# A change to a kernel

A Trainium2 kernel in raw Bass for eight cores. Each change is traced through the code before it is run; then its result is given, and at the end why.

## The inputs

From the reference program:

~~~python
D_MODEL = 1024
BATCH = 1
SEQ = 128
DEPTH = 1
DEC_BATCH = 1
DEC_SEQ = 2048
PAST_LEN = 256
GRID_W = 64
CHUNK = 128
D_A = 1024
H_A = 4
DH_A = D_A // H_A
D_B = 1024
G_B = 4
DG_B = D_B // G_B
N_IF = 2 * 2 * H_A
N_IN = 5 * D_A + N_IF + 3 * D_B + 2 * D_MODEL
EPS = 1e-6
kernel_name = "hybrid_mlstm_gmlp_diffusion_step"
_drawn_inputs = setup_inputs
def setup_inputs(seed: int = 0) -> dict:
    key = jax.random.key(seed)
    ks = jax.random.split(key, 20)
    nrm = lambda k, shape, s: jax.random.normal(k, shape, jnp.float32) * s
    f_bias = jnp.linspace(3.0, 6.0, H_A, dtype=jnp.float32)
    b_if = jnp.stack([nrm(ks[9], (DEPTH, 2, H_A), 0.1),
                      f_bias + nrm(ks[10], (DEPTH, 2, H_A), 0.1)], axis=2)
    return {
        "x_prompt": nrm(ks[0], (BATCH, SEQ, D_MODEL), 1.0),
        "x_sample": nrm(ks[1], (DEC_BATCH, DEC_SEQ, D_MODEL), 1.0),
        "c": nrm(ks[2], (DEC_BATCH, D_MODEL), 1.0),
        "state_C": nrm(ks[3], (DEC_BATCH, DEPTH, 2, H_A, DH_A, DH_A), 0.5),
        "state_n": nrm(ks[4], (DEC_BATCH, DEPTH, 2, H_A, DH_A), 0.5),
        "state_m": nrm(ks[5], (DEC_BATCH, DEPTH, 2, H_A), 1.0),
        "c_ctx": nrm(ks[6], (D_MODEL,), 1.0),
        "norm_g": 1.0 + nrm(ks[7], (DEPTH, D_MODEL), 0.02),
        "w_ada": nrm(ks[8], (DEPTH, D_MODEL, 3 * D_MODEL), 0.5 * D_MODEL ** -0.5),
        "b_ada": nrm(ks[11], (DEPTH, 3 * D_MODEL), 0.02),
        "w_in": nrm(ks[12], (DEPTH, D_MODEL, N_IN), D_MODEL ** -0.5),
        "b_if": b_if,
        "g_sgu": 1.0 + nrm(ks[13], (DEPTH, D_B), 0.02),
        "w_s": nrm(ks[14], (DEPTH, G_B, CHUNK, CHUNK), CHUNK ** -0.5),
        "b_s": 1.0 + nrm(ks[15], (DEPTH, G_B, CHUNK), 0.1),
        "w_proj_a": nrm(ks[16], (DEPTH, D_A, D_MODEL), D_A ** -0.5),
        "w_proj_b": nrm(ks[17], (DEPTH, D_B, D_MODEL), D_B ** -0.5),
        "w_out": nrm(ks[18], (DEPTH, D_MODEL, D_MODEL), D_MODEL ** -0.5),
        "norm_f": 1.0 + nrm(ks[19], (D_MODEL,), 0.02),
    }
def setup_inputs(seed=0):
    import zlib
    import numpy as np
    out = dict(_drawn_inputs(seed))
    spreads = {}
    factors = {'state_C': 8.0,
     'state_n': 4.378,
     'state_m': 6.591,
     'g_sgu': 8.0,
     'b_s': 4.942,
     'norm_f': 2.84}
    for name, (base, spread) in spreads.items():
        noise = np.random.default_rng([zlib.crc32(name.encode()), seed]).standard_normal(out[name].shape)
        drawn = base * np.exp(spread * noise) if base else spread * noise
        out[name] = __import__('jax').numpy.asarray(drawn.astype(out[name].dtype))
    for name, factor in factors.items():
        out[name] = (out[name] * factor).astype(out[name].dtype)
    return out
~~~

## The kernel

This version passes the check below. Parts that the changes do not touch are left out, as marked.

~~~python
from contextlib import ExitStack
import numpy as np
import concourse.bass as bass
from concourse import mybir
F32 = mybir.dt.float32
F32R = mybir.dt.float32r
ALU = mybir.AluOpType
ACT = mybir.ActivationFunctionType
AX = mybir.AxisListType
CORES = 8
P = 128
D = 1024
KT = D // P
H = 4
DH = D // H
DV = DH + 2
DE = DH + 1
HT = DH // P
N_IF = 4 * H
LAT = 16
OWNC = LAT // CORES
OWN = OWNC * P
CTXO = P // CORES
TOK = CTXO + OWN
REM = LAT - OWNC
NCH = 1 + OWNC + REM
HO = TOK + P
NU = 2 + REM // 2
PAIRS = KT // 2
PER_PAIR = 4
MOD_UNITS = PAIRS * PER_PAIR
# ... lines 32 to 39 left out
MOD_LATE = 12
UNIT = 1024
# ... lines 42 to 44 left out
        self.kind, self.j, self.g, self.units, self.i, self.p = kind, j, g, units, i, i % 2
def make_steps():
    steps, unit = [], 0
# ... lines 48 to 54 stand in the diff
        units = list(range(unit, unit + n))
        unit += n
# ... lines 57 to 59 left out
STEPS, UNITS = make_steps()
FIRST = {}
for _s in STEPS:
    FIRST.setdefault(_s.kind, _s.i)
GROUPS = REM // 2
LATE = FIRST["vb"]
LAST_KV = LATE - 1
# ... lines 67 to 75 left out
def spills_before(slot, n):
    return sum(m < n and at == slot for m, (_, at) in SPILL.items())
# ... lines 78 to 97 stand in the diff
                  ("rolemask", 2 * REM * H), ("cmask", 2 * CTXO), ("cupto", 2 * CTXO), ("pair_if", N_IF), ("b_if", N_IF), ("m0", 2 * H),
                  ("g_sgu", KT), ("norm_f", KT)):
    CONST[_name] = (_at, _at + _n)
    _at += _n
N_CONST = _at
N_FIRST = CONST["norm_g"][1]
def build(nc):
    def given(name, shape):
        return nc.dram_tensor(name, shape, F32, kind="ExternalInput").ap()
    def result(name, shape):
# ... lines 108 to 114 stand in the diff
    x_rem = given("x_rem", [REM, P, KT, P])
    c_cols = given("c_cols", [P, KT, 2])
    consts = given("consts", [P, N_CONST])
# ... lines 118 to 122 left out
    state0 = given("state0", [H, P, 2, HT, DE])
    y_out = result("y_out", [P, KT, TOK])
# ... lines 125 to 131 stand in the diff
        return top.enter_context(nc.semaphore(name))
    def sb(stack, name, shape, dt=F32):
        return stack.enter_context(nc.sbuf_tensor(name, shape, dt))
    with top:
        def same_place(stack, *tensors):
            made = []
            for name, shape, dt in tensors[:-1]:
                with nc.sbuf_tensor(name, shape, dt) as t:
# ... lines 140 to 143 left out
        cst = sb(top, "cst", [P, N_CONST])
        hown_raw, hown = zip(*(raw_and_part(top, f"hown{r}", [P, KT, HO]) for r in range(2)))
# ... lines 146 to 159 stand in the diff
        X = sb(top, "X", [P, 2, NCH, H])
        EX = sb(top, "EX", [P, 2 * REM * H + 4 * H])
# ... lines 162 to 170 left out
        ident, ones, pair_if, sum_parts = (const(n) for n in ("ident", "ones", "pair_if", "sum_parts"))
# ... lines 172 to 175 left out
        b_ada, norm_g, g_sgu, norm_f = (const(n) for n in ("b_ada", "norm_g", "g_sgu", "norm_f"))
# ... lines 177 to 180 left out
        with ExitStack() as st:
            x0 = sb(st, "x0", [P, KT, TOK])[:, :, :]
# ... lines 183 to 186 left out
            wif = sb(st, "wif", [P, KT, N_IF])[:, :, :]
# ... lines 188 to 190 left out
            mod_a = sb(st, "mod_a", [P, MOD_LATE, UNIT])
        hrem_raw, hrem = zip(*(raw_and_part(early, f"hrem{r}", [P, REM, KT, P]) for r in range(2)))
# ... lines 193 to 199 stand in the diff
            stage = [t[:, :, :] for t in stage_t]
        with ExitStack() as st:
            GS = sb(st, "GS", [P, NCH, 2, 2, H])
            AB = sb(st, "AB", [P, 2, NCH, H])
            TM, SI, WD = (sb(st, n, [P, 2, REM, H])[:, :, :, :] for n in ("TM", "SI", "WD"))
            GS, AB = GS[:, :, :, :, :], AB[:, :, :, :]
        state = [sb(early, f"run_state{s}", [P, 2, HT, DE])[:, :, :, :] for s in range(2)]
# ... lines 207 to 212 stand in the diff
        vN = sb(late, "vN", [P, OWNC + 1, H, DE])
        qT = sb(late, "qT", [P, KT, TOK])
        Sh = [sb(late, f"Sh{s}", [P, 2, HT, DE]) for s in range(2)]
        gateA, yahi = raw_and_part(late, "yahi", [P, KT, TOK])
        yT, uz, yblo = same_place(late, ("yT", [P, KT, TOK], F32), ("uz", [P, KT, TOK], F32), ("yblo", [P, KT, TOK], F32R))
        mg_sum, mglo = raw_and_part(late, "mglo", [P, KT, TOK])
        ga_ring = [sb(late, f"ga_ring{s}", [P, 2, TOK]) for s in range(2)]
        haT, yalo = raw_and_part(late, "yalo", [P, KT, TOK])
        ybhi, mghi, vb = same_place(late, ("ybhi", [P, KT, TOK], F32R), ("mghi", [P, KT, TOK], F32R), ("vb", [P, OWNC + 1, D], F32))
# ... lines 222 to 230 left out
        qs = sb(late, "qs", [P, 2, HT, OWN])
# ... lines 232 to 243 left out
        cB = sb(late, "cB", [P, 2 * H, CTXO])
        cem = sb(late, "cem", [P, 2 * H, CTXO])
# ... lines 246 to 258 stand in the diff
        side2 = top.enter_context(nc.psum_tensor("side2", [P, 512], F32))
# ... lines 260 to 274 stand in the diff
            sem(n) for n in ("sq_done", "tree_step", "tree_done", "ss_done", "ms_done", "pow_done", "diag_done", "bcast_done", "xhat_done",
                             "h32_done", "hhi_done", "h_ready", "half_made"))
        first_sq, first_tree, pair32, pair_hi, pair_ready = (sem(n) for n in ("first_sq", "first_tree", "pair32", "pair_hi", "pair_ready"))
        stage_act, stage_dve, rows_full, rows_copied, gates_done = (
            sem(n) for n in ("stage_act", "stage_dve", "rows_full", "rows_copied", "gates_done"))
        spilled = [sem(f"spilled{s}") for s in range(3)]
        chain, dve_step = sem("chain"), sem("dve_step")
        kv_done, kv_hi, kv_lo, own_done = sem("kv_done"), sem("kv_hi"), sem("kv_lo"), sem("own_done")
        s_loaded, s_init, s_made = [sem(f"s_loaded{s}") for s in range(2)], sem("s_init"), sem("s_made")
        s_stored = [sem(f"s_stored{s}") for s in range(2)]
        kT_made, v_made, vb_made = sem("kT_made"), sem("v_made"), sem("vb_made")
        late_loaded = {n: sem(f"late_{n}") for n in ("small", "q", "o", "u", "gb", "xown")}
# ... lines 287 to 308 left out
        def w_mod_at(m):
            return mod_a[:, m, :] if m < MOD_LATE else mod_b[:, m - MOD_LATE, :]
# ... lines 311 to 331 left out
        SQUARED_AT, SUMS_AT, ROOTS_AT, SCALED_AT, MODULATED_AT, HIGH_AT, LOW_AT, GATES_AT = ({s: [] for s in range(-1, len(STEPS))} for _ in range(8))
        STEP_OF = [0, 1] + [3 + (u - 2) * 9 // 4 for u in range(2, NU)]
# ... lines 334 to 338 left out
        MODULATED = [(1, 1), (2, 3), (4, 5), (6, 7), (8, 8)]
        HALVES = (range(KT // 2), range(KT // 2, KT))
        for n, (first, last) in enumerate(MODULATED):
            at = STEP_OF[last] + 3
            for half in range(2):
                MODULATED_AT[at + half].append((n, half))
            chunks = [-1] if n == 0 else list(range(2 * (first - 2), 2 * (last - 1)))
# ... lines 346 to 353 stand in the diff
        X_AT = {i: [] for i in range(len(STEPS))}
        for u in range(3, NU):
# ... lines 356 to 381 left out
        with nc.Block() as block:
            @block.sync
            def _(sp):
                def load(n):
                    if BEFORE[n] is not None:
                        sp.wait_ge(w_used, BEFORE[n] + 1)
# ... lines 388 to 394 stand in the diff
                    sp.dma_start(h_raw(1, u)[:, k, :, :], x_rem[2 * (u - 2) + k]).then_inc(x_loaded[2 + u % 2], 16)
                def spill(s):
                    if s.kind not in OUT_TO:
                        return
                    to, slot = SPILL[s.i - FIRST["q"]]
# ... lines 400 to 407 stand in the diff
                load_mod(2)
# ... lines 409 to 412 left out
                sp.dma_start(x1, x_ctx).then_inc(x_loaded[1], 16)
                load(3)
                sp.dma_start(cst[:, N_FIRST:], consts[:, N_FIRST:]).then_inc(more_const_loaded, 16)
# ... lines 416 to 419 left out
                sp.wait_ge(m_used, MOD_UNITS)
# ... lines 421 to 427 left out
                        load_x(u, k)
# ... lines 429 to 441 stand in the diff
                sp.wait_ge(y_stored, 16 * KT // 2)
            @block.gpsimd
            def _(pool):
# ... lines 445 to 447 left out
                nc.gpsimd.memset(csil[:, :, :], 0.0).then_inc(c_zero, 1)
# ... lines 449 to 465 left out
                def power(u):
                    pool.wait_ge(ms_done, u + 1)
                    if u:
                        nc.gpsimd.tensor_tensor(roots(u), roots(u), neghalf[:, 0:1].broadcast_to([P, len(token_tiles(u))]), ALU.pow).then_inc(pow_done, 1)
                        return
                    for t, (lo, hi) in enumerate(token_tiles(u)):
                        w = hi - lo
# ... lines 473 to 480 stand in the diff
                def load_state(h):
# ... lines 482 to 495 left out
                pool.wait_ge(w_used, STEPS[LAST_KV].units[-1] + 1)
# ... lines 497 to 501 left out
                def after(step):
                    pool.wait_ge(w_used, STEPS[LATE + step].units[-1] + 1)
                small = late_loaded["small"]
                for place, source in ((sel_raw[:, :, :], select), (wsT[:, :, :], ws_t), (wsC[:, :, :], ws_ctx), (trim[:, :, :], tri)):
# ... lines 506 to 526 stand in the diff
                    pool.dma_start(ga_ring[s][:, :, :], own_d[3][:, 2 * s:2 * s + 2, :]).then_inc(ga_loaded[s], 16)
# ... lines 528 to 533 left out
                pool.dma_start(xown[:, :, :], x_own).then_inc(late_loaded["xown"], 16)
# ... lines 535 to 562 left out
            def _(act):
# ... lines 564 to 630 left out
                def hook(name, arg):
                    if name == "scores":
                        h = arg
                        for d in range(2):
                            act.wait_ge(g_made, 2 * h + d + 1)
                            nc.scalar.activation(sc[:, d, :], Gb[:, d, :], ACT.Exp, bias=MS[:, d * H + h:d * H + h + 1],
                                                 scale=-1.0).then_inc(sc_made, 1)
                        for d in range(2):
                            act.wait_ge(arg_made, 2 * h + d + 1)
                            cut = P if d else 2 * P
                            for c, (lo, hi) in enumerate(((0, cut), (cut, 3 * P))):
                                last = nc.scalar.activation(pr[:, d, lo:hi], pr[:, d, lo:hi], ACT.Exp, bias=X[:, d, 1 + c, h:h + 1])
                            last.then_inc(e_made, 1)
                    elif name == "cscores":
                        act.wait_ge(carg_made, 1)
                        nc.scalar.activation(cP[:, :, :], cP[:, :, :], ACT.Exp).then_inc(ce_made, 1)
                    elif name == "mix" and arg == KT - 1:
                        act.wait_ge(yb32, KT)
                        nc.scalar.activation(ybhi[:, :, :], uz[:, :, :], ACT.Copy).then_inc(yb_hi, 1)
                def high_ya(n):
                    lo, hi = YA_TILES[n]
                    act.wait_ge(ya32, n + 1)
                    nc.scalar.activation(yahi[:, lo:hi, :], haT[:, lo:hi, :], ACT.Copy).then_inc(ya_hi, 1)
                def hooks(i):
                    for name, arg in HOOKS.get(i - 1, []):
# ... lines 656 to 661 stand in the diff
                act.wait_ge(wif_loaded, 16)
                nc.scalar.activation(few_if[0], wif, ACT.Copy).then_inc(wif_hi, 1)
# ... lines 664 to 712 left out
            def _(pe):
                uses = [0] * 4
                def take(b):
                    if uses[b]:
                        pe.wait_ge(side_read[b], uses[b])
                    elif b < 2:
                        pe.wait_ge(s_made, H * GROUPS)
                    elif b == 2:
                        pe.wait_ge(xhat_done, NU)
                    else:
                        pe.wait_ge(chain, 20)
                    uses[b] += 1
                    return side[b]
                def full(inst, b):
# ... lines 727 to 733 stand in the diff
                    for k in range(4):
# ... lines 735 to 756 left out
                def block_products(s, between):
# ... lines 758 to 776 left out
                    elif s.kind in ("v", "vb"):
                        for c in range(OWNC + 1):
                            lo = CTXO + c * P
                            out = b[:, c // 2, (c % 2) * DH:(c % 2 + 1) * DH]
                            for uu, n in enumerate(s.units):
                                pe.wait_ge(w_split, n + 1)
                                for k in range(4):
                                    K = 4 * uu + k
                                    for q, (l, r) in enumerate(PASSES):
                                        last = nc.tensor.matmul(out, hown[l][:, K, lo:lo + P], w_part(r, n)[:, k * DH:(k + 1) * DH],
# ... lines 787 to 792 stand in the diff
                        if s.kind == "pb" and s.j == 0:
# ... lines 794 to 797 left out
                        for uu, n in enumerate(s.units):
# ... lines 799 to 802 left out
                            for f in range(2):
                                for k in range(4):
                                    K = 4 * uu + k
# ... lines 806 to 837 left out
                    last.then_inc(bcast_done, 1)
# ... lines 839 to 863 stand in the diff
                    n = s.j * GROUPS + s.g
                    if n == 0:
                        pe.wait_ge(xhat_done, NU)
                        pe.wait_ge(rows_copied, len(GROUPED))
# ... lines 868 to 877 left out
                def hook(name, arg):
# ... lines 879 to 944 left out
                    elif name == "cheads":
                        pe.wait_ge(cps_made, 1)
                        out = take(3)
                        for k in range(KT):
# ... lines 949 to 954 stand in the diff
                            last = nc.tensor.transpose(out[:, a * P:(a + 1) * P], kT[:, HT * arg + a, OWN:NK], ident)
                        full(last, 3)
                    elif name == "cstate":
                        pe.wait_ge(kec_made, 2 * arg + 2)
# ... lines 959 to 1057 left out
            def _(dve):
                uses = [0] * 4
                chained = 0
                def then(inst):
                    nonlocal chained
                    chained += 1
                    inst.then_inc(dve_step, 1)
                    dve.wait_ge(dve_step, chained)
# ... lines 1066 to 1068 left out
                def filled(b):
                    uses[b] += 1
                    dve.wait_ge(side_full[b], uses[b])
                    return side[b]
# ... lines 1073 to 1130 left out
                def low_pair(j):
                    two = slice(2 * j, 2 * j + 2)
                    dve.wait_ge(pair_hi, j + 1)
                    nc.vector.tensor_tensor(hown[1][:, two, 0:TOK], hown_raw[1][:, two, 0:TOK], hown[0][:, two, 0:TOK].bitcast(F32),
# ... lines 1135 to 1140 stand in the diff
                    two = slice(2 * s.j, 2 * s.j + 2)
                    if s.kind in ("z", "zb"):
                        n = s.i - FIRST["q"]
                        dve.wait_ge(z_sig, sum(t.kind in ("z", "zb") for t in FIRST_PART[:n + 1]))
                        dve.wait_ge(*block_read(STEPS[s.i - 1]))
# ... lines 1146 to 1274 left out
                def own_maxima():
# ... lines 1276 to 1280 left out
                    for d in range(2):
                        to, of = CM[:, d, :], rows[0:H, d * OWN:(d + 1) * OWN]
                        if d:
                            to, of = to[:, ::-1], of[:, ::-1]
                        last = nc.vector.tensor_tensor_scan(to, zrow[:, :], of, LOWEST, ALU.add, ALU.max)
# ... lines 1286 to 1292 stand in the diff
                        nc.vector.tensor_tensor(cB[:, d * H:(d + 1) * H, :], LF[:, d, 0, :].unsqueeze(2).broadcast_to([P, H, CTXO]),
                                                cupto[:, d, :].unsqueeze(1).broadcast_to([P, H, CTXO]), ALU.mult)
# ... lines 1295 to 1298 left out
                def own_stabilisers():
                    cols = filled(3)[:, 0:2 * OWNC * H].rearrange("p (d c h) -> p d c h", d=2, h=H)
                    for d in range(2):
# ... lines 1302 to 1311 stand in the diff
                    got = filled(3)
                    flat = cem[:, :, :].rearrange("p d t -> p (d t)")
                    then(nc.vector.tensor_copy(cG[:, :, :].rearrange("p d t -> p (d t)"), got[:, 0:P]))
                    nc.vector.tensor_tensor(flat, cG[:, :, :].rearrange("p d t -> p (d t)"), got[:, P:2 * P], ALU.add).then_inc(cem_arg, 1)
                    dve.wait_ge(cem_arg, 1)
                    dve.sem_inc(side_read[3], 1)
# ... lines 1318 to 1326 left out
                def hook(name, arg):
# ... lines 1328 to 1402 left out
                    elif name == "cden":
# ... lines 1404 to 1408 left out
                        nc.vector.tensor_tensor(flat, flat, got, ALU.max).then_inc(side_read[3], 1)
                        dve.wait_ge(side_read[3], uses[3])
                        then(nc.vector.reciprocal(flat, flat))
                        then(nc.vector.tensor_tensor(cP[:, :, :], cP[:, :, :], cden[:, :, :], ALU.mult))
                        nc.vector.tensor_tensor(cps[:, :, :], cP[:, 0:H, :], cP[:, H:2 * H, :], ALU.add).then_inc(cps_made, 1)
                    elif name == "cheads":
# ... lines 1415 to 1420 stand in the diff
                            nc.vector.tensor_scalar(kec[:, d, :], got[:, 0:DH], EXc[:, d * H + arg:d * H + arg + 1], None,
                                                    ALU.mult).then_inc(kec_made, 1)
                        dve.wait_ge(kec_made, 2 * arg + 2)
                        dve.sem_inc(side_read[3], 1)
                    elif name == "cstate":
                        for b in range(4):
                            nc.vector.tensor_copy(Sh[arg % 2][:, b // 2, b % 2, :], filled(b)[:, 0:DE]).then_inc(side_read[b], 1)
# ... lines 1428 to 1448 stand in the diff
                    dve.wait_ge(ya_hi, n + 1)
                    nc.vector.tensor_tensor(yalo[:, lo:hi, :], haT[:, lo:hi, :], yahi[:, lo:hi, :].bitcast(F32), ALU.subtract).then_inc(ya_made, 1)
                then(nc.vector.memset(rdiag0[:, 0:P - 2 * N_IF], 0.0))
# ... lines 1452 to 1459 stand in the diff
                take_rows(0)
# ... lines 1461 to 1464 left out
                take_rows(1)
# ... lines 1466 to 1472 stand in the diff
                split(0)
# ... lines 1474 to 1482 left out
                for s in STEPS:
# ... lines 1484 to 1490 left out
                    for n in GATES_AT[i - 1] if i else []:
                        w = GROUPED[n][1] * P
# ... lines 1493 to 1499 stand in the diff
                        chain_sums()
# ... lines 1501 to 1506 left out
                    if i == LATE + 2:
                        own_maxima()
                        dve.wait_ge(late_loaded["small"], 16 * 5)
                        nc.vector.tensor_copy(sel[:, :, :], sel_raw[:, :, :]).then_inc(cm_parts, 1)
                    if i == LATE + 3:
# ... lines 1512 to 1518 stand in the diff
                        for c in range(OWNC):
# ... lines 1520 to 1527 left out
                    for k, n in enumerate(ahead(s)):
                        split(n)
# ... lines 1530 to 1546 stand in the diff
                    last = nc.vector.tensor_scalar(vss[0:hi - lo, 0, t:t + 1], side[Y_BANKS[t]][0:hi - lo, 0:1], 1.0 / D, EPS, ALU.mult, ALU.add)
# ... lines 1548 to 1558 left out
def tiles(w, lo, n):
    return w[:, lo:lo + n].reshape(KT, P, n).transpose(1, 0, 2)
# ... lines 1561 to 1563 left out
    at = lo + (np.array(order)[:, None] * DH + np.arange(DH)).ravel()
    return np.take(w, at, axis=axis)
# ... lines 1566 to 1575 left out
            t = np.concatenate([tiles(mine["kT"], s.j * DH, DH), tiles(mine["v"], s.j * DH, DH)], axis=2)
# ... lines 1577 to 1583 left out
def lay_mod(w_ada):
    out = np.empty((MOD_UNITS, P, UNIT), np.float32)
    for j in range(PAIRS):
        t = np.concatenate([tiles(w_ada, j * DH, DH), tiles(w_ada, D + j * DH, DH)], axis=2)
        for uu in range(PER_PAIR):
            half, e = uu % 2, uu // 2
# ... lines 1590 to 1596 stand in the diff
    return cols[:, order]
# ... lines 1598 to 1602 left out
    before = np.arange(REM) < core * OWNC
# ... lines 1604 to 1632 left out
    st = np.concatenate([sC, f(state_n)[0, 0][..., None]], axis=3).reshape(2, H, HT, P, DE)
# ... lines 1634 to 1636 left out
    in_maps, units = [], {}
    for core in range(CORES):
        order = head_order(core)
# ... lines 1640 to 1669 left out
~~~

## The check

Each version is built for the chip and then run in the instruction-level simulator with its race detector on. The run must end, and the outputs must be finite and agree with the reference within bounds. A version can fail by a data race, a semaphore race, a deadlock, NaN or inf, wrong values, a read of memory that it has not written, or a refusal by the build. The simulator fills memory that was never written with NaN and refuses most reads of bytes that still belong to an earlier tile.

## Change 1, to the kernel above

~~~diff
--- before.py
+++ after.py
@@ -48,7 +48,8 @@
     order = [("q", j) for j in range(4)]
     order += [(k, j) for j in range(4) for k in ("o", "z")] + [(k, j) for j in range(4) for k in ("u", "zb")]
     order += [(k, j) for k in ("ga", "gb") for j in range(4)] + [("kv", h) for h in range(H)]
-    order += [("vb", j) for j in range(4)] + [(k, j) for j in range(4) for k in ("kT", "v")]
+    order += [("vb", j) for j in range(4)]
+    order += [("kT", 0), ("v", 0), ("kT", 1), ("v", 1), ("kT", 2), ("kT", 3), ("v", 2), ("v", 3)]
     order += [(k, j) for k in ("pb", "pa", "out") for j in range(4)]
     for kind, j in order:
         n = 4 if kind == "kv" else 2
@@ -78,20 +79,19 @@
 def staged_before(n, by_act):
     return sum((s.kind in BY_ACT) == by_act for s in FIRST_PART[:n])
 HOOKS = {i: [] for i in range(len(STEPS) + 1)}
+MID = {LATE + 5: [("mix", k) for k in range(4)]}
 for _at, _name, _arg in [
-        (5, "scores", 0), (6, "mix", 0), (6, "mix", 1), (6, "mix", 2), (6, "mix", 3), (6, "heads", 0),
-        (7, "mix", 4), (7, "mix", 5), (7, "mix", 6), (7, "mix", 7), (7, "turn", 0), (7, "scores", 1), (8, "heads", 1),
-        (9, "turn", 1), (9, "scores", 2), (10, "heads", 2), (11, "turn", 2), (11, "cscores", 0), (11, "scores", 3),
-        (12, "heads", 3), (13, "cden", 0), (13, "turn", 3), (14, "cheads", 0), (15, "ckeys", 0), (16, "cstate", 0)]:
+        (5, "mix", 4), (5, "mix", 5), (5, "mix", 6), (5, "mix", 7), (6, "scores", 0), (7, "heads", 0), (8, "turn", 0), (8, "scores", 1), (9, "heads", 1),
+        (10, "turn", 1), (10, "scores", 2), (10, "cscores", 0), (11, "heads", 2), (12, "turn", 2), (12, "scores", 3), (12, "cden", 0),
+        (13, "heads", 3), (14, "turn", 3), (14, "cheads", 0), (15, "ckeys", 0), (16, "cstate", 0)]:
     HOOKS[LATE + _at].append((_name, _arg))
+HOOKS[LAST_KV - 2].append(("gate_half", 0))
+HOOKS[LAST_KV - 1].append(("gate_half", 1))
+HOOKS[LAST_KV].append(("gate_turn", 0))
 Y_TILES = ((0, P), (P, 2 * P), (2 * P, TOK))
 Y_BANKS = (2, 0, 1)
 YA_AFTER = (("cheads", 0),)
 YA_TILES = ((0, 8),)
-GATE_DOTS = {1: [0, 1], 2: [2], 3: [3, 4], 4: [5, 6], 5: [7]}
-LATE_UNIT = STEPS[LATE].units[0]
-GATE_LOADS = {LATE_UNIT + 4: [0, 1], LATE_UNIT + 5: [2, 3], LATE_UNIT + 9: [4], LATE_UNIT + 10: [5], LATE_UNIT + 11: [6], LATE_UNIT + 12: [7]}
-GATE_BUFS = 4
 CONST = {}
 _at = 0
 for _name, _n in (("ident", P), ("ones", P), ("sum_parts", 2), ("b_ada", 3 * KT), ("norm_g", KT), ("upto", 2 * P), ("role", 2 * REM * H),
@@ -108,7 +108,7 @@
         return nc.dram_tensor(name, shape, F32, kind="ExternalOutput").ap()
     w_units = given("w_units", [UNITS, P, UNIT])
     w_mod = given("w_mod", [MOD_UNITS, P, UNIT])
-    w_gate = given("w_gate", [KT, P, D])
+    w_gate = given("w_gate", [4, P, 2 * UNIT])
     w_if = given("w_if", [P, KT, N_IF])
     x_own = given("x_own", [P, KT, TOK])
     x_ctx = given("x_ctx", [P, KT, P])
@@ -125,7 +125,6 @@
     state_out = result("state_out", [P, 2, HT, DE])
     m_out = result("m_out", [1, 2 * H])
     own_d = nc.dram_tensor("own_d", [len(OUT_TO), P, KT, TOK], F32, kind="Internal").ap()
-    csil_d = nc.dram_tensor("csil_d", [P, KT, 2], F32, kind="Internal").ap()
     state_d = nc.dram_tensor("state_d", [H, P, 2, HT, DE], F32, kind="Internal").ap()
     top = ExitStack()
     def sem(name):
@@ -146,14 +145,16 @@
         whi = sb(top, "whi", [P, RING - 1, UNIT], F32R)
         wraw, wlo = raw_and_part(top, "wlo", [P, RING - 1, UNIT])
         cT, csig = (sb(top, n, [P, KT, 2]) for n in ("cT", "csig"))
+        csil = sb(top, "csil", [P, KT, 32])
         C0 = KT * 2 * N_IF
         few = sb(top, "few", [P, C0 - 2 * N_IF + P], F32R)
         few_if = [few[:, 0:C0].rearrange("p (k r n) -> p k r n", k=KT, r=2)[:, :, r, :] for r in range(2)]
+        wif_wide = sb(top, "wif_wide", [P, KT, 2 * N_IF])
         modT = sb(top, "modT", [P, 3 * KT, 2])
         modA = sb(top, "modA", [P, KT, 2])
         rcol = sb(top, "rcol", [P, 4 + 3])
         neghalf = sb(top, "neghalf", [P, 1])
-        with nc.sbuf_tensor("if_rows", [2 * N_IF, 4 * P], F32) as if_rows:
+        with nc.sbuf_tensor("if_rows", [P, 4 * P], F32) as if_rows:
             pass
         LF = sb(top, "LF", [P, 2, NCH, H])
         BT = sb(top, "BT", [P, 2, 2, NCH, H])
@@ -193,7 +194,6 @@
         SLOTS = 3
         with ExitStack() as st:
             rdiag = sb(st, "rdiag", [P, 2, 2 * P])
-            csil = sb(st, "csil", [P, KT, 32])
             whi_end = sb(st, "whi_end", [P, UNIT], F32R)
             wraw_end, wlo_end = raw_and_part(st, "wlo_end", [P, UNIT])
             stage_t = [sb(st, f"stage{s}", [P, 2, TOK]) for s in range(3)]
@@ -207,6 +207,8 @@
         kslot = [[sb(early, f"kslot{s}{r}", [P, DH], F32R)[:, :] for r in range(2)] for s in range(SLOTS)]
         vslot = [[sb(early, f"vslot{s}{r}", [P, DV], F32R)[:, :] for r in range(2)] for s in range(SLOTS)]
         early.close()
+        gate_w = [hrem_raw[1 - e][:, 2 * half:2 * half + 2, :, :].rearrange("p c k t -> p (c k t)") for half in range(2) for e in range(2)]
+        gate_rows = hrem_raw[0][:, 4, :, :].rearrange("p k t -> p (k t)")
         late = ExitStack()
         NK = OWN + P
         kT = sb(late, "kT", [P, KT, NK])
@@ -246,13 +248,10 @@
         cden = sb(late, "cden", [P, 2 * H, CTXO])
         cps = sb(late, "cps", [P, H, CTXO])
         yacc = sb(late, "yacc", [P, 2, TOK])
-        zrow = sb(late, "zrow", [H, OWN])
         kec = Gb
+        zrow = qs[0:H, 0, 0, :]
         mixt = yacc[:, 1, :]
         xown = qT
-        gate_w = [t[:, :, :].rearrange("p k t -> p (k t)")[:, b * D:(b + 1) * D] for t in (yT, mg_sum) for b in range(2)]
-        csil_rows = haT[:, :, :].rearrange("p k t -> p (k t)")[:, 0:2 * D].rearrange("p (f j) -> p f j", j=2)
-        products = kT[:, 5:, :].rearrange("p k t -> p (k t)")[:, 0:D]
         late.close()
         blk = [top.enter_context(nc.psum_tensor(f"blk{p}", [P, 2, 512], F32)) for p in range(2)]
         side01 = top.enter_context(nc.psum_tensor("side01", [P, 2, 512], F32))
@@ -260,15 +259,14 @@
         side3 = top.enter_context(nc.psum_tensor("side3", [P, 512], F32))
         side = [side01[:, 0, :], side01[:, 1, :], side2[:, :], side3[:, :]]
         w_loaded = [sem(f"w_loaded{s}") for s in range(RING)]
-        m_loaded = [sem(f"m_loaded{n}") for n in range(MOD_LATE // 2 + MOD_UNITS - MOD_LATE)]
+        m_loaded = [sem(f"m_loaded{n}") for n in range(MOD_UNITS)]
         m_used = sem("m_used")
         w_hi, w_split, w_used = sem("w_hi"), sem("w_split"), sem("w_used")
         side_full = [sem(f"side_full{b}") for b in range(4)]
         side_read = [sem(f"side_read{b}") for b in range(4)]
         const_loaded, more_const_loaded, c_loaded, wif_loaded = sem("const_loaded"), sem("more_const_loaded"), sem("c_loaded"), sem("wif_loaded")
         c_sig, c_zero, c_silu, wif_hi, wif_split = (sem(n) for n in ("c_sig", "c_zero", "c_silu", "wif_hi", "wif_split"))
-        csil_stored, csil_loaded, gate_dots = sem("csil_stored"), sem("csil_loaded"), sem("gate_dots")
-        gate_loaded = [sem(f"gate_loaded{b}") for b in range(GATE_BUFS)]
+        gate_loaded, gate_rows_made = [sem(f"gate_loaded{q}") for q in range(4)], sem("gate_rows_made")
         rows_taken, mod_turned, mod_made = sem("rows_taken"), sem("mod_turned"), sem("mod_made")
         x_loaded = [sem(f"x_loaded{u}") for u in range(4)]
         sq_done, tree_step, tree_done, ss_done, ms_done, pow_done, diag_done, bcast_done, xhat_done, h32_done, hhi_done, h_ready, half_made = (
@@ -346,8 +344,9 @@
             for k, c in enumerate(chunks):
                 HIGH_AT[at + 2 + k // 2].append((n, c))
                 LOW_AT[at + 3 + k // 2].append(c)
-            GATES_AT[at + 4 + (len(chunks) - 1) // 2].append(n)
-            GATES_END = at + 4 + (len(chunks) - 1) // 2 + 1
+            gates_at = at + 2 if n else at + 4
+            GATES_AT[gates_at].append(n)
+            GATES_END = gates_at + 1
         GROUPED = [(0, 3, 1)] + [(3 + at, min(4, REM - at), 1 + min(at + 4, REM)) for at in range(0, REM, 4)]
         CH = GATES_END + 1
         assert CH + 3 <= FIRST["kv"]
@@ -388,7 +387,7 @@
                     sp.dma_start(w_raw(n), w_units[n]).then_inc(w_loaded[SLOT[n]], 16)
                 def load_mod(j):
                     for m in range(PER_PAIR * j, PER_PAIR * (j + 1)):
-                        sp.dma_start(w_mod_at(m), w_mod[m]).then_inc(m_loaded[m // 2 if m < MOD_LATE else m - MOD_LATE // 2], 16)
+                        sp.dma_start(w_mod_at(m), w_mod[m]).then_inc(m_loaded[m], 16)
                 def load_x(u, k):
                     if u >= 4 and k == 0:
                         sp.wait_ge(sq_done, u - 2)
@@ -400,8 +399,6 @@
                     sp.wait_ge(*block_read(s))
                     sp.dma_start(own_d[to][:, 2 * s.j:2 * s.j + 2, :], stage[slot]).then_inc(spilled[slot], 16)
                 sp.dma_start(cT[:, :, :], c_cols).then_inc(c_loaded, 16)
-                sp.dma_start(x0, x_own).then_inc(x_loaded[0], 16)
-                sp.dma_start(cst[:, 0:N_FIRST], consts[:, 0:N_FIRST]).then_inc(const_loaded, 16)
                 load_mod(0)
                 load_mod(1)
                 sp.dma_start(wif, w_if).then_inc(wif_loaded, 16)
@@ -429,13 +426,10 @@
                 spill(STEPS[FIRST["kv"] - 1])
                 for n in range(KV_UNITS + RING - 1, UNITS):
                     load(n)
-                    if n == LATE_UNIT + 4:
-                        sp.wait_ge(csil_stored, 16)
-                        sp.dma_start(csil_rows, csil_d.rearrange("p k j -> (p k) j").unsqueeze(0).broadcast_to([P, D, 2])).then_inc(csil_loaded, 16)
-                    for k in GATE_LOADS.get(n, []):
-                        if k >= GATE_BUFS:
-                            sp.wait_ge(gate_dots, k - GATE_BUFS + 1)
-                        sp.dma_start(gate_w[k % GATE_BUFS], w_gate[k]).then_inc(gate_loaded[k % GATE_BUFS], 16)
+                    if n == STEPS[LATE].units[0]:
+                        for q in range(4):
+                            sp.wait_ge(kv_done, (H - 1) * (GROUPS - 1) + q // 2 + 1)
+                            sp.dma_start(gate_w[q], w_gate[q]).then_inc(gate_loaded[q], 16)
                 for f in range(0, KT, 2):
                     sp.wait_ge(y_scaled, f // 2 + 1)
                     sp.dma_start(y_out[:, f:f + 2, :], yT[:, f:f + 2, :]).then_inc(y_stored, 16)
@@ -473,8 +467,6 @@
                         last = nc.gpsimd.tensor_tensor(roots(u)[0:w, t:t + 1], roots(u)[0:w, t:t + 1], neghalf[0:w, 0:1], ALU.pow)
                     last.then_inc(pow_done, 1)
                 power(0)
-                pool.wait_ge(c_silu, 1)
-                pool.dma_start(csil_d, csig[:, :, :]).then_inc(csil_stored, 16)
                 for u in range(1, NU):
                     tree(u)
                     power(u)
@@ -506,21 +498,19 @@
                     pool.dma_start(place, source).then_inc(small, 16)
                 after(0)
                 pool.dma_start(bsr[:, :, :], b_s).then_inc(small, 16)
+                pool.dma_start(uz[:, :, :], own_d[2]).then_inc(late_loaded["u"], 16)
                 after(1)
                 pool.dma_start(qT[:, :, :], own_d[0]).then_inc(late_loaded["q"], 16)
                 after(2)
                 pool.dma_start(Sh[0][:, :, :, :], state_d[0]).then_inc(sh_loaded[0], 16)
                 after(3)
                 pool.dma_start(Sh[1][:, :, :, :], state_d[1]).then_inc(sh_loaded[1], 16)
-                after(4)
-                pool.dma_start(gateA[:, :, :], own_d[1]).then_inc(late_loaded["o"], 16)
                 pool.wait_ge(vms_done, 1)
                 nc.gpsimd.tensor_tensor(vss[:, 1, :], vss[:, 1, :], neghalf[:, 0:1].broadcast_to([P, OWNC + 1]),
                                         ALU.pow).then_inc(vpow_done, 1)
-                pool.wait_ge(gate_dots, 6)
-                pool.dma_start(uz[:, :, :], own_d[2]).then_inc(late_loaded["u"], 16)
+                after(5)
+                pool.dma_start(gateA[:, :, :], own_d[1]).then_inc(late_loaded["o"], 16)
                 after(7)
-                pool.wait_ge(gate_dots, KT)
                 pool.dma_start(mg_sum[:, :, :], own_d[4]).then_inc(late_loaded["gb"], 16)
                 after(8)
                 for s in range(2):
@@ -656,6 +646,8 @@
                         hook(name, arg)
                         if (name, arg) in YA_AFTER:
                             high_ya(YA_AFTER.index((name, arg)))
+                act.dma_start(x0, x_own).then_inc(x_loaded[0], 16)
+                act.dma_start(cst[:, 0:N_FIRST], consts[:, 0:N_FIRST]).then_inc(const_loaded, 16)
                 act.wait_ge(c_loaded, 16)
                 nc.scalar.activation(csig[:, :, :], cT[:, :, :], ACT.Sigmoid).then_inc(c_sig, 1)
                 square(0)
@@ -727,7 +719,7 @@
                     inst.then_inc(side_full[b], 1)
                 def mod_products(m):
                     j, uu = m // PER_PAIR, m % PER_PAIR
-                    pe.wait_ge(m_loaded[m // 2 if m < MOD_LATE else m - MOD_LATE // 2], 32 if m < MOD_LATE else 16)
+                    pe.wait_ge(m_loaded[m], 16)
                     if uu == 0 and j >= 2:
                         pe.wait_ge(rows_taken, j - 1)
                     half, cols = uu % 2, slice((uu // 2) * DH, (uu // 2 + 1) * DH)
@@ -787,6 +779,9 @@
                                                                 start=(K == 0 and q == 0), stop=(K == KT - 1 and q == 2))
                                 if c == OWNC:
                                     last.then_inc(w_used, 1)
+                            if c == 0:
+                                for name, arg in MID.get(s.i, []):
+                                    hook(name, arg)
                     else:
                         src, lo, hi = {"kT": (hown, CTXO, HO), "pb": ((ybhi, yblo), 0, TOK), "pa": ((yahi, yalo), 0, TOK),
                                        "out": ((mghi, mglo), 0, TOK)}.get(s.kind, (hown, 0, TOK))
@@ -839,25 +834,31 @@
                 def gates(n):
                     first, chunks, units = GROUPED[n]
                     w = chunks * P
-                    pe.wait_ge(h_ready, units)
                     if n == 0:
+                        pe.wait_ge(h_ready, units)
                         pe.wait_ge(wif_split, 1)
                         pe.wait_ge(mod_made, PAIRS)
-                    else:
-                        pe.wait_ge(rows_copied, n)
+                        for K in range(KT):
+                            at = 2 * N_IF * K
+                            for r in (1, 0):
+                                last = nc.tensor.matmul(side[1][:, 0:w], few[:, at:at + P], hown[r][:, K, CTXO:HO],
+                                                        start=(K == 0 and r == 1), stop=(K == KT - 1 and r == 0))
+                        last.then_inc(rows_full, 1)
+                        return
+                    pe.wait_ge(rows_copied, n)
+                    pe.wait_ge(h32_done, 2 * (n + 1))
                     for K in range(KT):
-                        at = 2 * N_IF * K
-                        for r in (1, 0):
-                            src = hown[r][:, K, CTXO:HO] if n == 0 else hrem[r][:, first - 3:first - 3 + chunks, K, :]
-                            last = nc.tensor.matmul(side[1][:, 0:w], few[:, at:at + P], src,
-                                                    start=(K == 0 and r == 1), stop=(K == KT - 1 and r == 0))
+                        q = 32 * (K % 4)
+                        last = nc.tensor.matmul(side[1][q:q + 32, 0:w], wif_wide[:, K, :], hrem_raw[1][:, first - 3:first - 3 + chunks, K, :],
+                                                start=(K < 4), stop=(K >= 4), tile_position=(0, q))
                     last.then_inc(rows_full, 1)
                 def turn_gates(n):
                     first, chunks, _ = GROUPED[n]
                     pe.wait_ge(rows_copied, n + 1)
                     for k in range(chunks):
                         c = (1, 2, 0)[k] if n == 0 else first + k
-                        last = nc.tensor.matmul(side[3][:, c * N_IF:(c + 1) * N_IF], if_rows[:, k * P:(k + 1) * P], pair_if[0:2 * N_IF, :],
+                        parts = P if n else 2 * N_IF
+                        last = nc.tensor.matmul(side[3][:, c * N_IF:(c + 1) * N_IF], if_rows[0:parts, k * P:(k + 1) * P], pair_if[0:parts, :],
                                                 start=True, stop=True)
                     last.then_inc(gates_done, 1)
                 def own_state(s):
@@ -949,6 +950,22 @@
                             last = nc.tensor.matmul(out[:, k * CTXO:(k + 1) * CTXO], vN[:, OWNC, k // HT, (k % HT) * P:(k % HT + 1) * P],
                                                     cps[:, k // HT, :], start=True, stop=True)
                         full(last, 3)
+                    elif name == "gate_half":
+                        for e in range(2):
+                            out = side[2 + e] if arg else take(2 + e)
+                            pe.wait_ge(gate_loaded[2 * arg + e], 16)
+                            for k in range(4):
+                                q = 32 * k
+                                last = nc.tensor.matmul(out[q:q + 32, 0:512], csil[:, 4 * arg + k, :], gate_w[2 * arg + e][:, k * 512:(k + 1) * 512],
+                                                        start=(arg == 0), stop=(arg == 1), tile_position=(0, q))
+                            if arg:
+                                full(last, 2 + e)
+                    elif name == "gate_turn":
+                        pe.wait_ge(gate_rows_made, 2)
+                        out = take(2)
+                        for n in range(KT):
+                            last = nc.tensor.matmul(out[:, 2 * n:2 * n + 2], gate_rows[:, n * P:(n + 1) * P], sum_parts, start=True, stop=True)
+                        full(last, 2)
                     elif name == "ckeys":
                         out = take(3)
                         for a in range(HT):
@@ -1135,6 +1152,8 @@
                                             ALU.subtract).then_inc(pair_ready, 1)
                 def low(c):
                     dve.wait_ge(hhi_done, c + 2)
+                    if c >= 0:
+                        dve.wait_ge(rows_full, c // 4 + 2)
                     nc.vector.tensor_tensor(chunk_part(1, c), chunk_raw(1, c), chunk_part(0, c).bitcast(F32), ALU.subtract).then_inc(h_ready, 1)
                 def evacuate(s):
                     b = blk[s.p]
@@ -1286,7 +1305,7 @@
                     last.then_inc(side_read[3], 1)
                     then(nc.vector.memset(CMs_raw[:, :, :], 0.0))
                     then(nc.vector.tensor_copy(CMs[:, :, :], CMs_raw[:, :, :]))
-                    dve.wait_ge(side_read[3], 1)
+                    dve.wait_ge(side_read[3], uses[3])
                     then(nc.vector.tensor_copy(CMs[0:H, :, :], CM))
                     nc.vector.tensor_tensor(CMs[32:SROWS, :, :], CM, CMs[0:H, :, :].bitcast(F32), ALU.subtract)
                     for d in range(2):
@@ -1302,10 +1321,10 @@
                         last = nc.vector.tensor_tensor(em[:, d, :, :], cols[:, d, :, :],
                                                        MS[:, d * H:(d + 1) * H].unsqueeze(1).broadcast_to([P, OWNC, H]), ALU.max)
                     last.then_inc(side_read[3], 1)
-                    dve.wait_ge(side_read[3], 2)
+                    dve.wait_ge(side_read[3], uses[3])
                     nc.vector.tensor_tensor(em[:, :, :, :], em[:, :, :, :], BT[:, 0, :, 1:1 + OWNC, :], ALU.add).then_inc(em_arg, 1)
                     nc.vector.tensor_reduce(cgm[:, 0:1], filled(2)[:, 0:P], AX.X, ALU.max).then_inc(side_read[2], 1)
-                    dve.wait_ge(side_read[2], 1)
+                    dve.wait_ge(side_read[2], uses[2])
                     then(nc.vector.tensor_scalar(cgm[:, 0:1], cgm[:, 0:1], 0.0, None, ALU.max))
                     nc.vector.tensor_scalar(cdiag[:, :], ident, cgm[:, 0:1], None, ALU.mult).then_inc(cg_made, 1)
                 def context_stabilisers():
@@ -1415,6 +1434,18 @@
                         nc.vector.tensor_tensor(haT[:, :, 0:CTXO], filled(3)[:, 0:KT * CTXO].rearrange("p (k t) -> p k t", k=KT),
                                                 gateA[:, :, 0:CTXO], ALU.mult).then_inc(side_read[3], 1)
                         dve.wait_ge(side_read[3], uses[3])
+                    elif name == "gate_half":
+                        for e in range(2 if arg else 0):
+                            nc.vector.tensor_copy(gate_rows[:, e * 512:(e + 1) * 512], filled(2 + e)).then_inc(gate_rows_made, 1)
+                        if arg:
+                            dve.wait_ge(gate_rows_made, 2)
+                            dve.sem_inc(side_read[2], 1)
+                            dve.sem_inc(side_read[3], 1)
+                    elif name == "gate_turn":
+                        parts = filled(2)[:, 0:2 * KT].rearrange("p (k j) -> p k j", j=2)
+                        nc.vector.tensor_tensor(modT[:, 2 * KT:, :], parts, b_ada[:, 2 * KT:].unsqueeze(2).broadcast_to([P, KT, 2]),
+                                                ALU.add).then_inc(side_read[2], 1)
+                        dve.wait_ge(side_read[2], uses[2])
                     elif name == "ckeys":
                         got = filled(3)
                         for d in range(2):
@@ -1428,21 +1459,6 @@
                         for b in range(4):
                             dve.wait_ge(side_read[b], uses[b])
                         dve.sem_inc(cst_copied, 1)
-                def gate_dot(k):
-                    dve.wait_ge(csil_loaded, 16)
-                    dve.wait_ge(gate_loaded[k % GATE_BUFS], 16 * (k // GATE_BUFS + 1))
-                    col = 2 * KT + k
-                    if k:
-                        dve.wait_ge(gate_dots, k)
-                    for j in range(2):
-                        last = nc.vector.scalar_tensor_tensor(out=gate_w[k % GATE_BUFS] if j else products, in0=gate_w[k % GATE_BUFS], scalar=1.0, in1=csil_rows[:, :, j],
-                                                              op0=ALU.mult, op1=ALU.mult, accum_out=modT[:, col, j:j + 1])
-                    last.then_inc(gate_dots, 1)
-                    if k == KT - 1:
-                        dve.wait_ge(gate_dots, KT)
-                        nc.vector.tensor_tensor(modT[:, 2 * KT:, :], modT[:, 2 * KT:, :], b_ada[:, 2 * KT:].unsqueeze(2).broadcast_to([P, KT, 2]),
-                                                ALU.add).then_inc(gate_dots, 1)
-                        dve.wait_ge(gate_dots, KT + 1)
                 def low_ya(n):
                     lo, hi = YA_TILES[n]
                     dve.sem_inc(ya32, 1)
@@ -1452,8 +1468,7 @@
                 nc.vector.tensor_copy(few[:, C0:], rdiag0[:, 0:P - 2 * N_IF])
                 dve.wait_ge(c_sig, 1)
                 dve.wait_ge(c_zero, 1)
-                then(nc.vector.tensor_tensor(csig[:, :, :], cT[:, :, :], csig[:, :, :], ALU.mult))
-                nc.vector.tensor_copy(csil[:, :, 0:2], csig[:, :, :]).then_inc(c_silu, 1)
+                nc.vector.tensor_tensor(csil[:, :, 0:2], cT[:, :, :], csig[:, :, :], ALU.mult).then_inc(c_silu, 1)
                 first_squares()
                 dve.wait_ge(const_loaded, 16)
                 mean_square(0)
@@ -1466,7 +1481,9 @@
                 low_pair(0)
                 make_mod(1)
                 modulate_pair(1)
+                then(nc.vector.memset(wif_wide[:, :, :], 0.0))
                 dve.wait_ge(wif_hi, 1)
+                nc.vector.tensor_copy(wif_wide[:, :, 0:N_IF], wif)
                 nc.vector.tensor_tensor(few_if[1], wif, few_if[0].bitcast(F32), ALU.subtract).then_inc(wif_split, 1)
                 low_pair(1)
                 take_rows(2)
@@ -1493,7 +1510,8 @@
                         dve.wait_ge(rows_full, n + 1)
                         if n:
                             dve.wait_ge(gates_done, n)
-                        nc.vector.tensor_copy(if_rows[:, 0:w], side[1][0:2 * N_IF, 0:w]).then_inc(rows_copied, 1)
+                        parts = P if n else 2 * N_IF
+                        nc.vector.tensor_copy(if_rows[0:parts, 0:w], side[1][0:parts, 0:w]).then_inc(rows_copied, 1)
                     if i == CH:
                         chain_gates()
                     if i == CH + 1:
@@ -1512,7 +1530,7 @@
                         own_stabilisers()
                     if i == LATE + 4:
                         context_stabilisers()
-                    if i == LATE + 6:
+                    if i == LATE + 5:
                         dve.wait_ge(vpow_done, 1)
                         dve.wait_ge(late_loaded["small"], 16 * 5)
                         nc.vector.tensor_scalar(wss[:, :, 0:CTXO], wsC[:, :, :], vss[:, 1, OWNC:OWNC + 1], None, ALU.mult)
@@ -1530,17 +1548,17 @@
                         if k == 0:
                             for u in ROOTS_AT[i]:
                                 diagonal(u)
-                    for k in GATE_DOTS.get(i - LATE, []):
-                        gate_dot(k)
                     for u in SCALED_AT[i]:
                         scale(u)
                     if i == FIRST["kv"]:
                         chain_slots()
                     for c in LOW_AT[i]:
                         low(c)
-                    if i == LATE + 5:
+                    if i == LATE + 4:
                         dve.wait_ge(vss_done, OWNC + 1)
                         nc.vector.tensor_scalar(vss[:, 1, :], vss[:, 0, :], 1.0 / D, EPS, ALU.mult, ALU.add).then_inc(vms_done, 1)
+                    for name, arg in MID.get(i, []):
+                        hook(name, arg)
                 evacuate(STEPS[-1])
                 dve.wait_ge(ycol, 1)
                 for t, (lo, hi) in enumerate(Y_TILES):
@@ -1590,7 +1608,8 @@
             out[PER_PAIR * j + uu] = t[:, 4 * half:4 * half + 4, e * DH:(e + 1) * DH].reshape(P, UNIT)
     return out
 def lay_gate(w_ada):
-    return np.ascontiguousarray(w_ada[:, 2 * D:].reshape(KT, P, KT, P).transpose(2, 3, 1, 0).reshape(KT, P, D))
+    halves = [tiles(w_ada, 2 * D + e * 512, 512) for e in range(2)]
+    return np.ascontiguousarray(np.stack([halves[e][:, 4 * k:4 * k + 4].reshape(P, 2 * UNIT) for k in range(2) for e in range(2)]))
 def mod_columns(cols):
     pairs = np.arange(KT).reshape(PAIRS, 2)
     order = [c for two in pairs for c in (*two, *(KT + two))] + list(range(2 * KT, 3 * KT))
~~~

### Trace

1. The diff in order.
- `make_steps`: the kT/v order becomes kT0 v0 kT1 v1 kT2 kT3 v2 v3. Hooks are retimed, `MID` is added, and `gate_half`/`gate_turn` run in the last kv steps.
- `GATE_*` tables and `csil_d` go; `w_gate` becomes [4, P, 2048].
- `csil` moves to `top`, `wif_wide` is new, and `if_rows` gets P partitions.
- `gate_w` and `gate_rows` are views of `hrem_raw`; `zrow` is a view of `qs`.
- There is one `m_loaded` per unit, a `gate_loaded` per quarter, and a new `gate_rows_made`.
- `GATES_AT` becomes `at + 2` for n > 0.
- SP loads gate quarters behind `kv_done`; x0 and the first constants move to the ACT queue.
- Pool loads uz after step 0 and gateA after step 5.
- PE: `gates(n)` for n > 0 uses fp32 column tiles, `MID` hooks sit inside a v step, and gate hooks are new.
- DVE: `low` waits on `rows_full`, `side_read` waits become relative, gate hooks replace `gate_dot`, and the vss/wss work moves one step earlier.
- Host: the body of `lay_gate` is new.

2. Gate grouping. `STEP_OF` is 0, 1, 3, 5, 7, 9, 12, 14, 16. The values of `at` are 4, 8, 12, 17, 19, so gates run at 8, 10, 14, 19, 21. `GATES_END` is 22 and `CH` is 23. `FIRST["kv"]` is 28, so the assertion holds at 26.

3. Does `low` overwrite fp32 h before PE reads it? `gates(1)` reads chunks 0..3, `gates(2)` 4..7, `gates(3)` 8..11 and `gates(4)` 12, 13. `dve.wait_ge(rows_full, c // 4 + 2)` gives 2 for c = 0, 3 for c = 4 and 5 for c = 13. `rows_full` reaches 5 with five groups, which closes it. The producer side waits `h32_done` at `2 * (n + 1)`, matching two halves per entry of `MODULATED`; the increment itself is left out. For group 1, DVE's low begins at step 11 and PE's gate products are at 10, needing the group 0 copy made in DVE step 9. No cycle appears.

4. PSUM flags in `gates(n)`. K = 0..3 start in quadrants 0, 32, 64, 96, and K = 4..7 add in the same quadrants. The Trainium skill says `first_mm` clears only the bank on the written quadrants, so no start wipes another sum. Each output is 32 rows by at most 512 columns, one bank.

5. `wif_wide`: memset with a chained wait, then columns 0..15 copied after `wif_hi`. The next DVE instruction increments `wif_split`, and PE waited for that in `gates(0)`. Vector instructions are strict FIFO, so the copy finished. Rows q+16..q+31 are zeros, not NaN. The turn multiplies `if_rows[0:P]` by `pair_if[0:P]`, which needs the 16-row identity repeated down all 128 rows. The host line filling `pair_if` is left out; the constant does occupy P rows.

6. `if_rows` at 128 partitions: bytes per partition stay 2048, and allocation already reserved every partition. The tensors sharing its place already overlapped rows 0..31, so their lifetimes are unchanged.

7. Gate weights over `hrem`. Quarter q = 2·half + e uses chunks 2·half and 2·half+1, which is 2·8·128 = 2048 elements, equal to `2 * UNIT`. The step field `s.g` with `n = s.j * GROUPS + s.g` shows seven kv steps per head. The wait is `(H - 1) * (GROUPS - 1) + q // 2 + 1`, i.e. 19, 19, 20, 20. If `kv_done` rose on every step, 19 would be head 2, group 4, and head 3 would later read destroyed chunks. Does it rise on every step? In the v branch a unit's last product carries `then_inc(w_used, 1)`; if a head's last group signals by `w_used` likewise, `kv_done` rises six times a head, and 19 is head 3 group 0 exactly, 20 is group 1. The incrementing lines are left out. The formula fits the second count precisely, but printed code does not prove it.

8. `gate_half`: at LAST_KV-2, `take(2)` and `take(3)`, then four starts per bank in four quadrants. At LAST_KV-1 the same quadrants accumulate and `full` follows each bank. DVE acts only for arg 1: `filled(2)` and `filled(3)` wait for 1, copy, increment `gate_rows_made` to 2, then raise `side_read[2]` and `side_read[3]`. Both engines count one use. The later absolute waits on 1 and 2 became `uses[...]`, so the shift is absorbed.

9. Values: `csil[:, 4*arg+k, :]` meets K-tile 4·arg+k; `lay_gate` stacks k outer, e inner, matching q. Rows 32k+j hold parts, the other rows are zero from the memset, and `sum_parts` folds them into modT columns 16..23. `b_ada` is added once.

10. `gate_rows` is chunk 4 of `hrem_raw[0]`, last read by head 3 group 2. DVE writes it after `side_full` from the group 5 hook, so PE order closes the overwrite. PE reads it in the hook of LAST_KV. If late storage begins where hrem did, its offset 16384..20480 falls in `vN` (12288 upward). The v evacuations start seven steps later. Pool's lines after `pool.wait_ge(w_used, STEPS[LAST_KV].units[-1] + 1)` are left out, so a fill of vN there cannot be excluded or asserted. The printed small loads go to sel, wsT, wsC, trim and bsr, not vN.

11. uz after `after(0)`: the gate views were last read around LAST_KV, and the old gate buffers in yT are gone. The mg_sum load likewise loses only the wait for removed readers. gateA still has its `o` semaphore.

12. Late order: kT at LATE+4, 6, 8, 9; v at 5, 7, 10, 11. Scores come at 6, 8, 10, 12, heads at 7, 9, 11, 13, cscores at 10. Each is at least one step after its producer, and head order is kept. `MID` issues mix 0..3 inside v0 after c = 0. PE needs `wss`, made in DVE step LATE+5 from `vpow_done`; Pool needs `vms_done`, from DVE's end of LATE+4. DVE runs `MID` after that step's splits, so PE and DVE use side banks in one order and no cycle shows.

13. `zrow` is in qs: its scan runs at LATE+2, scores start at LATE+6. Its zero fill is left out, but its name and shape are kept. Space: top grows 2048 bytes, early returns 1024 (csil), late returns 1024 (zrow), for a net gain of 1024; the total cannot be formed.

14. Weighing: the riskiest access is the gate-weight DMA over hrem chunks 0..3, closed by the `kv_done` wait if the last group of a head signals elsewhere. Next are `pair_if` below row 32 and the `gate_rows` read beside late fills. No printed line shows a failure, so the forecast is a pass, with a race as the main alternative.

Verdict before the run: it passes the check (chance of passing: 72 in 100).

### Result

The version failed with a data race.

~~~text
RaceCondition: Single-core race (core 0)
WRITE(whi_end) without proper synchronization with prior op READ(TM) which is DVE instruction #189, but this WRITE is only synchronized with DVE instructions through #177.
Prior Instruction I-6894 : DVE TensorScalarPtr out=[dt.float32@SI_set+56:[[112, 128], [4, 14]]] in=[dt.float32@cst_set+128:[[890, 128], [1, 14]], 0, dt.float32@TM_set+56:[[112, 128], [4, 14]]] op0=AluOpType.mult reverse0=False op1=AluOpType.add reverse1=False apply_transpose=False is_tensor_scalar_addr=False is_scalar_tensor_tensor=True is_tensor_tensor_scan=True negate_second_output=False 
Current Instruction I-828 : ACT Activation out=[dt.float32r@whi_end_set:[[1024, 128], [1, 1024]]] in=[dt.float32@wlo_end_raw_set:[[1024, 128], [1, 1024]], 0, 1, 0] func=ActivationFunctionType.Copy  update:S[w_hi]++1
~~~

## Trying a fix

The message orders ACT's write of whi_end only after DVE #177, while DVE scan #189 still reads TM; no buffer of the gate path is named. Two stacks, each opened as `with ExitStack() as st:`, take one base in turn. In the second, GS is 1088 bytes per partition, AB 544, and TM, SI and WD 448 each, so TM is at 1632..2080 and WD ends at 2976. In the first, rdiag takes 2048 and csil took 1024, so whi_end began at 3072. Moving csil to top slid it to 2048, over the end of TM and all of SI and WD, which weight splits do not wait for. The repair must keep whi_end beyond 2976. A 1024-byte spacer where csil stood also restores the later overlaps. zrow was last in its stack, so its removal moves nothing.

~~~diff
--- before.py
+++ after.py
@@ -195,4 +195,5 @@
         with ExitStack() as st:
             rdiag = sb(st, "rdiag", [P, 2, 2 * P])
+            sb(st, "chain_room", [P, KT, 32])
             whi_end = sb(st, "whi_end", [P, UNIT], F32R)
             wraw_end, wlo_end = raw_and_part(st, "wlo_end", [P, UNIT])
~~~

whi_end starts at 3072 again, 96 bytes past WD, so this overlap is gone. The first stack grows from 16768 to 17792 bytes. The run_state, kslot and vslot tensors laid over the same base take about 20560, so the peak should not rise. csil stays in top for the gate products. The main risk is a second fault behind this one: the kv_done count, pair_if below row 32, or gate_rows beside late fills. Chance of passing: 77 in 100.

The patched version passed the check.

The run confirms the cause: room of `csil`'s old size is enough, and no second fault showed. The patch cures the fault. It adds no wait and gives up 1024 bytes in the first stack, below the taller `run_state` group, so no part of the change is lost. What the first try says of the weight splits' waits rests on left-out lines and the message. Its "must" is too strong: a wait that ordered the writes of `whi_end` and the uses of the chain tensors would also have repaired the race. The patched version was not run on a chip.

## Why change 1 failed

The deciding rule comes from the allocation order and the message: bytes shared by two engines, at least one of which writes them, need a wait between them, and the waits of the weight ring were written for disjoint bytes. Before the change only the place of `csil` kept `whi_end` clear of the chain tensors.

A chip would be exposed too: the Trainium skill's architecture page calls unsynchronised access to one memory a real hazard. Weights could replace chain values, and SI or WD writes could damage weights. Which happens there is not shown by these runs.

The trace in hindsight. Step 13 went wrong. It wrote "early returns 1024 (csil)" and treated the removal as a matter of total space only, as if a tensor taken from the middle of a stack moved nothing that matters. The sum is also wrong as a saving: `csil` stood in a stack below the taller `run_state` group, so the peak of the early storage does not fall by 1024.

The hunk itself prints `rdiag`, the deleted `csil` and `whi_end` in order, and the next `with ExitStack() as st:` prints the chain tensors, so both sets of offsets could be summed. Step 2 had put `CH` at 23, before kv at 28, while the weight ring is still turning, so the clash could be suspected.

Steps 6, 7, 10 and 13 did ask about overlaid lifetimes, for `if_rows`, the `hrem` views and `zrow`, but no step asked about `whi_end` and the chain tensors. The suspicions of steps 7 and 10, and the doubt about `pair_if` in step 5, are not borne out: the patched version keeps those lines unchanged and passes. Step 14's sentence "No printed line shows a failure" was false.

To carry over. When a change removes or moves a tensor inside a stack whose bytes a later stack reuses, recompute the offsets of both stacks. Check every newly overlapping pair for a wait, since the removed tensor may have been the padding that kept them apart.
